# A change to a kernel

A Trainium2 kernel in raw Bass. Each change is traced through the code before it is run; then its result is given, and at the end why.

## The inputs

From the reference program:

~~~python
D_MODEL = 1024
BATCH = 1
SEQ = 512
DEPTH = 2
HG_HEADS = 4
HG_DIM = 128
HG_WIDTH = HG_HEADS * HG_DIM
HG_CHUNK = 64
NSA_HEADS = 8
NSA_KV_HEADS = 2
NSA_GROUP = NSA_HEADS // NSA_KV_HEADS
NSA_DIM = 64
NSA_WIDTH = NSA_HEADS * NSA_DIM
NSA_KV_WIDTH = NSA_KV_HEADS * NSA_DIM
CMP_LEN = 32
CMP_STRIDE = 16
CMP_HIDDEN = 256
SLC_LEN = 64
SLC_TOP = 16
SLC_QBLOCK = 32
WINDOW = 512
SWA_QBLOCK = 128
N_BRANCH = 3
MIX_WIDTH = HG_WIDTH + NSA_WIDTH
D_FF = ((8 * D_MODEL + 3 * 256 - 1) // (3 * 256)) * 256
ROPE_THETA = 10000.0
RMS_EPS = 1e-6
NEG = -1e30
FORCED_SCORE = 1e9
IN_SPLITS = (HG_WIDTH, HG_WIDTH, HG_WIDTH, HG_WIDTH, NSA_WIDTH,
             NSA_KV_WIDTH, NSA_KV_WIDTH, NSA_KV_WIDTH, NSA_KV_WIDTH, NSA_KV_WIDTH, NSA_KV_WIDTH,
             NSA_HEADS * N_BRANCH)
IN_WIDTH = sum(IN_SPLITS)
IN_SPLIT_POINTS = tuple(int(v) for v in np.cumsum(IN_SPLITS)[:-1])
DEPTH_2 = 1
HEAD_DIM = 64
FOX_HEADS = 8
FOX_WIDTH = FOX_HEADS * HEAD_DIM
DIFF_HEADS = 4
def setup_inputs(seed=0):
    out = dict(first_inputs(seed))
    for name, value in second_inputs(seed + 1).items():
        if name != "x":
            out[name + "_2"] = value
    return out
def setup_inputs(seed=0):
    import zlib
    import numpy as np
    out = dict(_drawn_inputs(seed))
    spreads = {}
    factors = {'hg_lb_logits': 5.621,
     'q_gain': 4.261,
     'k_gain': 4.115,
     'cmp_pe_k': 3.168,
     'g_mix_2': 3.455,
     'b_fgate_2': 4.58,
     'lambda_q2_2': 3.255,
     'lambda_k2_2': 8.0,
     'g_diff_sub_2': 7.875,
     'g_cross_2': 8.0,
     'g_mem_2': 8.0,
     'g_ffn_2': 2.915,
     'b_group_2': 8.0,
     'b_expert_2': 8.0,
     'g_final_2': 2.757}
    for name, (base, spread) in spreads.items():
        noise = np.random.default_rng([zlib.crc32(name.encode()), seed]).standard_normal(out[name].shape)
        drawn = base * np.exp(spread * noise) if base else spread * noise
        out[name] = __import__('jax').numpy.asarray(drawn.astype(out[name].dtype))
    for name, factor in factors.items():
        out[name] = (out[name] * factor).astype(out[name].dtype)
    return out
~~~

## The kernel

This version passes the check below. Parts that the changes do not touch are left out, as marked.

~~~python
from contextlib import ExitStack
import numpy as np
import concourse.bass as bass
from concourse import mybir
F32 = mybir.dt.float32
F32R = mybir.dt.float32r
BF16 = mybir.dt.bfloat16
I32 = mybir.dt.int32
ALU = mybir.AluOpType
ACT = mybir.ActivationFunctionType
AX = mybir.AxisListType
P = 128
T = 512
D = 1024
KO = D // P
QT = T // P
DEPTH = 2
HEADS = 8
CMP_N = (T - 32) // 16 + 1
FF = 2816
FFC = FF // P
RING = 4
MEM = 256
NEXP = 32
# ... lines 25 to 32 left out
T_WO = 34
T_FFI = 42
T_FFO = 86
T_LAYER = 108
# ... lines 37 to 39 left out
C_MIX, C_FFN, C_GN, C_QG, C_KG, C_PE, C_LB, NCOL = 0, 8, 16, 17, 18, 21, 85, 93
ARENA = 20480
# ... lines 42 to 50 left out
TWO_PI = 2 * np.pi
ROPES = 7
# ... lines 53 to 59 stand in the diff
    evac=20,
    f=4, ln=4, kd=4, kqexp=4, ediff=4, eexp=4, e=4, gram=16, at=16, qk=4,
    vh=4, vn=2,
    stat=ROPES, rrstd=ROPES, qn=ROPES, rot=ROPES, rope=ROPES,
    gatem=1, gate=1, gatet=1, gates=1,
    kz=1, dbuild=2, hid=2, kc=1, kce=1, vc=1, vcc=1,
# ... lines 66 to 73 stand in the diff
          w_gate, w_up, w_down, hm_dram, y_dram, out):
    ctx = ExitStack()
    with ctx:
        def sb(name, shape, dt=F32):
            return ctx.enter_context(nc.sbuf_tensor(name, shape, dt))
        PS = ctx.enter_context(nc.psum_tensor("PS", [P, 8, 512], F32))
        xT = sb("xT", [P, KO, T])
        def aliased(dt, *shapes):
            with ExitStack() as scope:
                return [scope.enter_context(nc.sbuf_tensor(name, shape, dt)) for name, shape in shapes]
        xh, xl = aliased(F32R, ("xh", [P, KO, T]), ("xl", [P, KO, T]))
        xraw = sb("xraw", [P, 2 * KO * T])
        xn = xraw[:, 0:KO * T].rearrange("p (a b) -> p a b", b=T)
        xr = xraw[:, KO * T:].rearrange("p (a b) -> p a b", b=T)
# ... lines 88 to 93 left out
        lcol = sb("lcol", [P, NCOL])
# ... lines 95 to 99 left out
        eps = sb("eps", [P, 4])
        grp = eps[:, 2:4]
        sq2 = sb("sq2", [P, 2, T])
        lnb = sb("lnb", [P, T])
        cos, sin = tabs[:, 0:T], tabs[:, T:2 * T]
        ones_d, ones_h, ones_64, rotm, ident = (mats[:, i * P:i * P + P] for i in range(5))
        valid0 = mats[:, 5 * P:5 * P + 1]
# ... lines 107 to 109 left out
        arena = sb("arena", [P, ARENA])
        def at_(off, *shape):
            n = int(np.prod(shape))
            assert off + n <= ARENA, (off, n)
            v = arena[:, off:off + n]
            if len(shape) == 2:
                v = v.rearrange("p (a b) -> p a b", b=shape[1])
            elif len(shape) == 3:
                v = v.rearrange("p (a b c) -> p a b c", b=shape[1], c=shape[2])
            elif len(shape) == 4:
                v = v.rearrange("p (a b c d) -> p a b c d", b=shape[1], c=shape[2], d=shape[3])
            return v
        kT = at_(3584, 4, T)
        qT = at_(5632, 4, T)
        mixT = at_(3584, 8, T)
# ... lines 125 to 131 left out
        VC = at_(19968, 2, 4, 64)
        E = at_(0, LEVELS, T)
        craw = at_(18944, 2, T)
# ... lines 135 to 140 stand in the diff
        memn = at_(12288, KO, MEM)
        merged = sga[:, 0:8, :]
        LOADED = dict(G=8192, U=12288, D=16384)
# ... lines 144 to 148 left out
        def low(w, k):
            return arena_r[:, LOADED[w] + 1024 * k:LOADED[w] + 1024 * k + 1024]
# ... lines 151 to 158 left out
        ftmp = sb("ftmp", [P, 2, T])
# ... lines 160 to 164 left out
        gtmp = sb("gtmp", [P, 8 * P])
        xs, = aliased(F32R, ("xs", [P, 2, 2, T]))
# ... lines 167 to 169 left out
        rstd = rrs[:, 0, :]
# ... lines 171 to 173 left out
        DB = ekb[:, :, :].rearrange("p (v a) (g s) -> p v a g s", a=2, g=2)
# ... lines 175 to 177 left out
        Lt = sb("Lt", [P, 2, 24])
        Rc = sb("Rc", [P, 24])
        gates = sb("gates", [P, QT, 24])
        oa = qg
        mixtok = ftmp[:, 0, :]
# ... lines 183 to 185 left out
        sems = {k: ctx.enter_context(nc.semaphore(k)) for k in EV}
# ... lines 187 to 191 left out
        a_ch = ctx.enter_context(nc.semaphore("a_ch"))
        v_ch = ctx.enter_context(nc.semaphore("v_ch"))
# ... lines 194 to 224 left out
        MS = {k: ctx.enter_context(nc.semaphore("m_" + k)) for k in (
            "go", "gx", "gy", "lgT", "lgs", "tr", "te", "hd", "lg", "rq", "rp", "A", "rk", "ro", "oh",
            "tb", "ti", "xt", "xea", "xev", "sl", "hm", "ht", "he", "hl", "yea", "yev", "gf", "fa", "fs", "ff",
            "useG", "useU", "useD", "highG", "highU", "highD", "lowG", "lowU", "lowD")}
        MS.update({k: [ctx.enter_context(nc.semaphore(f"m_{k}{u}")) for u in range(n)]
                   for k, n in (("xg", 2), ("wG", 2), ("wU", 2), ("wD", 2), ("yd", 2), ("yg", QT))})
        def lin(i, u, mult=1, c=0):
# ... lines 232 to 246 left out
        def nth(name, l, n):
            return l * EV[name] + (n + CREDIT.get(name, 0))
        def nsa_items():
# ... lines 250 to 263 stand in the diff
                        n = P * (qt + 1)
                        sc = [(0, n, qr[:, h % 4, q], kz[:, br, g, 0:n]), (n - P, n, ident_b, causal_b)]
# ... lines 266 to 279 stand in the diff
            sc = [(0, n, q, kk)] + list(extra) + [(n - P, n, ident_b, causal_b)]
            return dict(kind=kind, n=n, sc=sc, nb=qt + 1, pv=pv, L=L)
        def block2_items():
            items = []
            for qt in range(QT):
                qs, n = slice(qt * P, qt * P + P), P * (qt + 1)
                this = []
                for h in range(8):
                    half = slice(64 * (h % 2), 64 * (h % 2) + 64)
                    pv = [(PS[:, 5, 64 * h:64 * h + 64], kb, fv[:, kb, 64 * h:64 * h + 64], kb == 0, kb == qt)
# ... lines 290 to 292 left out
                for i in range(4):
                    for c in range(2):
                        half = slice(64 * c, 64 * c + 64)
                        pv = [(PS[:, 6 + c, P * i:P * i + P], kb, dv[:, kb, P * i:P * i + P], kb == 0, kb == qt)
# ... lines 297 to 309 left out
        def cross_items(k0, t0):
            items = []
            for qt in range(QT):
                this = []
# ... lines 314 to 326 left out
        def number(items, k0=0, t0=0):
# ... lines 328 to 346 left out
        NSA = nsa_items()
        BL2 = block2_items()
        CROSS = cross_items(64, 72)
        LAG_T, LAG_V = 3, 4
        block = ctx.enter_context(nc.Block())
        @block.sync
        def _(sp):
# ... lines 354 to 366 left out
            sp.dma_start(par[:, 0:M_END], par_in).then_inc(sems["b_in"], 16)
            sp.dma_start(gtmp[:, 0:T].bitcast(I32), pos_in).then_inc(sems["b_in"], 16)
            sp.dma_start(memn[:, :, :], memT_in).then_inc(sems["b_in"], 16)
            load_tiles(PARAMS2_AT, NTILES)
            sp.wait_ge(sems["xs"], nth("xs", DEPTH, 8))
# ... lines 372 to 381 stand in the diff
                    if prev != "first":
                        load("D", i, u - 1, expert(-1))
# ... lines 384 to 427 left out
                                        ).then_inc(sems["split"], 1)
            def unsplit(base, t):
                pool.wait_ge(slot[t % RING], base * (16 // RING) + 16 * (t // RING + 1))
                pool.wait_ge(sems["split"], base + t)
                pool.sem_inc(sems["whi"], 1)
                pool.sem_inc(sems["split"], 1)
# ... lines 434 to 503 left out
        def _(act_e):
            def ln_exp_tables():
                if tables["set"] != "ln exp":
                    act_e.preload_act_table_set("natural_log_exp_and_others")
                tables["set"] = "ln exp"
            tables = {"set": None}
            def norm_rstd(l, n, hn, m, src=xT, w=T, bank=0):
                ln_exp_tables()
                for c in range(KO):
# ... lines 513 to 516 left out
                        act_e.wait_ge(sems["sqsum"], nth("sqsum", l, i - 1))
                    nc.scalar.activation(sq2[:, c % 2, 0:w], src[:, c, :], ACT.Square).then_inc(sems["sq"], 1)
                act_e.wait_ge(sems["sqsum"], nth("sqsum", l, 8 * n + 8))
                nc.scalar.activation(lnb[:, 0:w], PS[:, bank, 0:w], ACT.Ln, bias=eps[:, 0:1]).then_inc(a_ch, 1)
                act_e.wait_ge(a_ch, a_step())
                nc.scalar.activation(rstd[:, 0:w], lnb[:, 0:w], ACT.Exp, scale=-0.5).then_inc(sems["rstd"], 1)
                if m is not None:
# ... lines 524 to 529 stand in the diff
                return ch["base"] + ch["n"]
            def head_squares(l, h):
                if h >= 2:
                    act_e.wait_ge(sems["hst"], nth("hst", l, h - 1))
                nc.scalar.activation(sq2[:, h % 2, :], mixT[:, h, :], ACT.Square).then_inc(sems["hsq"], 1)
# ... lines 535 to 540 left out
            def evac(l, t):
# ... lines 542 to 552 left out
                    ins = rope_evac(l, t - 12, src, T)
                else:
# ... lines 555 to 561 stand in the diff
                elif kind == "feat":
                    evac(l, i)
# ... lines 564 to 609 left out
                                         ACT.Identity).then_inc(sems["gates"], 1)
                elif kind == "kz":
                    act_e.wait_ge(sems["rope"], nth("rope", l, 6))
                    act_e.wait_ge(sems["tile"], nth("tile", l, T_V + 2))
                    for br in range(2):
                        for g in range(2):
                            ins = nc.scalar.activation(kz[:, br, g, :], kr[:, br, :], ACT.Identity,
                                                       scale=grp[:, g:g + 1])
# ... lines 618 to 635 left out
                elif kind == "hn":
# ... lines 637 to 647 left out
                    nc.scalar.activation(lnb[:, :], PS[:, 2 + i % 2, :], ACT.Ln, bias=eps[:, 0:1]).then_inc(a_ch, 1)
                    act_e.wait_ge(a_ch, a_step())
                    nc.scalar.activation(rrs[:, i % 2, :], lnb[:, :], ACT.Exp, scale=-0.5).then_inc(sems["hrs"], 1)
                elif kind == "attention":
                    attend(l, NSA)
# ... lines 653 to 661 stand in the diff
            def step2(kind, i):
                l = DEPTH
                if kind == "norm":
# ... lines 665 to 733 left out
                        act_e.wait_ge(sems["tr"], nth("tr", l, it["t3"] + 1))
                        if it["sum3"]:
                            act_e.wait_ge(sems["pt"], nth("pt", l, it["t3"] + 1))
# ... lines 737 to 824 left out
            for qt in range(QT):
# ... lines 826 to 829 left out
                nc.scalar.activation(small[:, 4 + qt:5 + qt], small[:, qt:qt + 1], ACT.Ln, scale=1.0 / D,
                                           bias=eps[:, 0:1]).then_inc(a_ch, 1)
# ... lines 832 to 835 left out
        def _(v):
            ch = {"base": 0, "n": 0}
            def v_step():
                ch["n"] += 1
                return ch["base"] + ch["n"]
            def low_parts(l, m):
                for c in range(KO):
# ... lines 843 to 859 stand in the diff
                    low_parts(l, i)
                elif kind == "gate_h":
                    v.wait_ge(sems["evac"], nth("evac", l, i + 1))
                    nc.vector.tensor_scalar(ftmp[:, i % 2, :], kT[:, i, :], lcol[:, C_LB + 4 + i:C_LB + 5 + i],
                                                  lcol[:, C_LB + i:C_LB + i + 1], ALU.mult, ALU.add).then_inc(v_ch, 1)
# ... lines 865 to 932 left out
                elif kind == "dbuild":
                    v.wait_ge(sems["evac"], nth("evac", l, 19 + i))
                    for part in range(2):
                        for g in range(2):
                            for hf in range(2):
# ... lines 938 to 940 left out
                                dst = DB[64 * hf:64 * hf + 64, i, part, g, :].rearrange("p (s j) -> p s j", j=8)
# ... lines 942 to 969 left out
                elif kind == "hn":
                    v.wait_ge(sems["hrs"], nth("hrs", l, i + 1))
                    nc.vector.scalar_tensor_tensor(out=mixT[:, i, :], in0=mixT[:, i, :],
                                                         scalar=lcol[:, C_GN:C_GN + 1], in1=rrs[:, i % 2, :],
                                                         op0=ALU.mult, op1=ALU.mult).then_inc(v_ch, 1)
                    v.wait_ge(v_ch, v_step())
# ... lines 976 to 995 stand in the diff
                            v.wait_ge(sems["tile"], l * T_LAYER + j * 2 + (T_FFO + u - 1 + RING))
                            nc.vector.tensor_copy(xs[:, u, 0, :], act[:, j * 2 + u, :]).then_inc(sems["xsh"], 1)
                            v.wait_ge(sems["xsh"], l * FFC + j * 2 + (u + 1))
                            nc.vector.tensor_tensor(xs[:, u, 1, :], act[:, j * 2 + u, :], xs[:, u, 0, :], ALU.subtract
                                                    ).then_inc(sems["xs"], 1)
                    residual(l, 1, T_FFO + FFC)
            def step2(kind, i):
                l = DEPTH
                if kind == "norm":
                    n = NORMS2[i][0]
                    v.wait_ge(sems["rstd"], nth("rstd", l, n + 1))
                    for c in range(KO):
                        g = (M_MIX, M_MEM, M_CROSS, M_FFN)[i] + c
                        buf, src, w = (xr, xT, T) if i in (0, 2) else (memn, memn, MEM) if i == 1 else (xn, xT, T)
                        nc.vector.scalar_tensor_tensor(out=buf[:, c, :], in0=src[:, c, :], scalar=par[:, g:g + 1],
                                                       in1=rstd[:, 0:w], op0=ALU.mult, op1=ALU.mult
                                                       ).then_inc(sems["xr" if i in (0, 2) else "xn"], 1)
# ... lines 1013 to 1101 left out
                        v.wait_ge(sems["pt"], nth("pt", l, 72 + 20))
# ... lines 1103 to 1105 left out
            def by_head(x, d):
                return x.rearrange("p (h d) -> p h d", d=d)
# ... lines 1108 to 1116 left out
                nc.vector.sem_inc(sems["mixtok"], 1)
# ... lines 1118 to 1121 left out
                ins.then_inc(sems["ofree"], 1)
                v.wait_ge(sems["ofree"], nth("ofree", l, qt + 1))
# ... lines 1124 to 1132 left out
                                        ).then_inc(sems["mixtok"], 1)
                v.wait_ge(sems["mixtok"], nth("mixtok", l, 2 * qt + 2))
            def cross_combine(l, qt):
                nc.vector.reciprocal(Rc[:, 0:4], Lt[:, qt % 2, 0:4]).then_inc(v_ch, 1)
                v.wait_ge(v_ch, v_step())
                nc.vector.tensor_tensor(by_head(ftmp[:, 0, 0:256], 64), by_head(PS[:, 5, 0:256], 64),
                                              Rc[:, 0:4].unsqueeze(2).broadcast_to([P, 4, 64]), ALU.mult
                                              ).then_inc(v_ch, 1)
# ... lines 1141 to 1181 stand in the diff
                    if it and it["kind"] != "mix":
                        k = it["k"]
                        v.wait_ge(sems["sc"], nth("sc", l, k + 1))
# ... lines 1185 to 1188 left out
                                v.wait_ge(sems["tr"], nth("tr", l, it["t3"] + 1))
# ... lines 1190 to 1202 left out
                        v.wait_ge(sems["tr"], nth("tr", l, t + 1))
                        if "pv2" in it:
                            v.wait_ge(sems["pv"], nth("pv", l, it["pv2"] + 1))
# ... lines 1206 to 1219 left out
                                ins = nc.vector.tensor_copy(it["dst"], src)
                        else:
                            if it["kind"] == "cmp":
                                nc.vector.tensor_reduce(it["L"], Pr[it["k"] % 3][:, 0:P].rearrange(
                                    "p (h n) -> p h n", n=32), AX.X, ALU.add)
                            ins = nc.vector.tensor_copy(PTs[t % 2][:, 0:n], PS[:, 3 + t % 2, 0:n])
                        ins.then_inc(sems["pt"], 1)
                    it = items[s - LAG_V] if 0 <= s - LAG_V < len(items) else None
                    if it and "last" in it:
                        v.wait_ge(sems["pv"], nth("pv", l, it["k"] + 1))
                        if it["t"] >= 0:
                            v.wait_ge(sems["pt"], nth("pt", l, it["t"] + 1))
# ... lines 1232 to 1501 left out
        def _(pe):
            mm = nc.tensor.matmul
            def mm3(out, a, b, start, stop):
                mm(out, a[0], b[0], start=start, stop=False)
                mm(out, a[0], b[1], start=False, stop=False)
                return mm(out, a[1], b[0], start=False, stop=stop)
            def weights(t, cols):
                return whi[:, t % 2, cols], wlo[:, t % RING, cols]
            def feature_major(l, out, t, wait, wait_low=None):
                if wait is None:
                    for c in range(KO):
                        ins = mm3(out, weights(t, slice(c * P, c * P + P)), (xh[:, c, :], xl[:, c, :]),
                                  start=(c == 0), stop=(c == 7))
                    return ins
                for c in range(KO):
                    pe.wait_ge(sems["xh"], nth("xh", l, wait + c + 1))
                    for w in weights(t, slice(c * P, c * P + P)):
                        mm(out, w, xh[:, c, :], start=(c == 0 and w.name == whi.name), stop=False)
                for c in range(KO):
                    pe.wait_ge(sems["xn"], nth("xn", l, (wait if wait_low is None else wait_low) + c + 1))
# ... lines 1522 to 1528 stand in the diff
                    t = tile_of(i)
                    pe.wait_ge(sems["split"], nth("split", l, t + 1))
                    pe.wait_ge(sems["evac"], nth("evac", l, i - 1))
                    feature_major(l, PS[:, i % 2, :], t, 0 if i == 0 else None).then_inc(sems["tile"], 1)
# ... lines 1533 to 1535 left out
                    pe.wait_ge(sems["split"], nth("split", l, T_HI + i + 1))
# ... lines 1537 to 1545 left out
                    pe.wait_ge(sems["split"], nth("split", l, T_V + i + 1))
# ... lines 1547 to 1599 left out
                        pe.wait_ge(sems["gates"], nth("gates", l, 1))
# ... lines 1601 to 1604 left out
                            pe.wait_ge(sems["split"], nth("split", l, t + 1))
# ... lines 1606 to 1667 left out
                elif kind == "attention":
# ... lines 1669 to 1674 left out
                    pe.wait_ge(sems["rope"], nth("rope", l, 7))
                    attend(l, NSA)
# ... lines 1677 to 1694 stand in the diff
                        for u in range(4):
                            t = T_FFO + 1 + u
                            pe.wait_ge(sems["split"], l * T_LAYER + j * 4 + (t + 1))
                            pe.wait_ge(sems["xs"], l * EV["xs"] + j * 4 + (8 + 2 + u))
                            kouter(l, None, t, 9 + u, False, False)
                    kouter(l, T_FFO + FFC - 1, T_FFO + FFC - 1, 8 + FFC - 1, False, (l + 1, 0))
            def step2(kind, i):
# ... lines 1702 to 1710 left out
                    pe.wait_ge(sems["split"], nth("split", l, t + 1))
# ... lines 1712 to 1714 left out
                            pe.wait_ge(sems["xn"], nth("xn", l, 8 + c + 1))
# ... lines 1716 to 1731 left out
                        pe.wait_ge(sems["xn"], nth("xn", l, 16))
# ... lines 1733 to 1735 left out
                        pe.wait_ge(sems["split"], nth("split", l, t0 + q + 1))
# ... lines 1737 to 1763 left out
                    pe.wait_ge(sems["pt"], nth("pt", l, 72))
                    pe.wait_ge(sems["p"], nth("p", l, 64))
                    for c in range(8):
                        pe.wait_ge(sems["split"], nth("split", l, B_AB + c + 1))
# ... lines 1768 to 1774 left out
                elif kind == "kouter":
                    if i == 0:
                        pe.wait_ge(sems["ofree"], nth("ofree", l, 4))
                        for k in range(8):
                            kouter(l, B_WO + k, B_WO + k, k, k == 0, k == 7 and (l, 2))
                    else:
                        pe.wait_ge(sems["p"], nth("p", l, 80))
                        pe.wait_ge(sems["pt"], nth("pt", l, 72 + 20))
                        pe.wait_ge(sems["ofree"], nth("ofree", l, 8))
                        for k in range(2):
                            kouter(l, B_CO + k, B_CO + k, 8 + k, k == 0, k == 1 and (l, 3))
            def square_sum(l, n, c, bank=0, w=T):
# ... lines 1787 to 1806 stand in the diff
                    if it and it["kind"] != "mix":
                        k = it["k"]
# ... lines 1809 to 1811 left out
                            pe.wait_ge(sems["pt"], nth("pt", l, 72))
# ... lines 1813 to 1815 left out
                        ins.then_inc(sems["sc"], 1)
                    it = items[s - LAG_T] if 0 <= s - LAG_T < len(items) else None
                    if it:
                        t = it["t"]
# ... lines 1820 to 1835 stand in the diff
                        if it.get("first", 0):
                            pe.wait_ge(sems["ofree"], nth("ofree", l, it["first"]))
                        for o, b, rhs, start, stop in it["pv"]:
                            ins = mm(o, PTs[it["t"] % 2][:, b * P:b * P + P], rhs, start=start, stop=stop)
                        ins.then_inc(sems["pv"], 1)
# ... lines 1841 to 1852 left out
                pe.wait_ge(sems["xn"], nth("xn", DEPTH, 24 + c + 1))
# ... lines 1854 to 1962 left out
STEPS2 = (
# ... lines 1964 to 1969 left out
    + [("attention", 0), ("merge", 0), ("kouter", 0), ("norm", 2), ("feat", 34), ("feat", 35), ("cross", 0),
       ("kouter", 1), ("norm", 3)])
EARLY = 5
# ... lines 1973 to 1979 stand in the diff
    out = np.zeros((NTILES, P, 1024), np.float32)
    for l in range(DEPTH):
# ... lines 1982 to 2052 left out
        for j, br in enumerate((1, 2, 0)):
# ... lines 2054 to 2059 left out
def misc_weights(a):
    out = np.zeros((P, DEPTH, MISC), np.float32)
    for l in range(DEPTH):
        out[:, l, 0:192] = lhs_tile(a["w_in"][l][:, 3328:3352]).reshape(P, 192)
# ... lines 2064 to 2069 stand in the diff
    ang = np.arange(T, dtype=np.float32)[None, :] * freqs[np.arange(P) % half][:, None]
    p = np.arange(P)
# ... lines 2072 to 2090 left out
    for qt in range(QT):
# ... lines 2092 to 2101 left out
def kernel(**inputs):
# ... lines 2103 to 2107 left out
    arrays = {
# ... lines 2109 to 2114 left out
        "par_in": block2_params(a),
        "sel_in": np.ascontiguousarray(np.broadcast_to((np.arange(P)[:, None, None] == np.arange(8)[None, :, None]),
# ... lines 2117 to 2123 stand in the diff
           for k, x in arrays.items()}
    hm_dram = nc.dram_tensor("hm_dram", (T, D), F32, kind="Internal").ap()
# ... lines 2126 to 2130 left out
~~~

## The check

Each version is built for the chip and then run in the instruction-level simulator with its race detector on. The run must end, and the outputs must be finite and agree with the reference within bounds. A version can fail by a data race, a semaphore race, a deadlock, NaN or inf, wrong values, a read of memory that it has not written, or a refusal by the build. The simulator fills memory that was never written with NaN and refuses most reads of bytes that still belong to an earlier tile. The race detector takes semaphore waits and drains, with what follows from them, as order. Queue order serves between TensorE's matmuls and transposes, except in the row-tile case below; on another engine it does not order a compute instruction's write after an earlier compute instruction's read, whatever the distance. It also counts as data races, when nothing orders them, two engines on one PSUM bank and 32-partition quadrant, reads included; two matmuls from different row tiles of one tiling mode into one bank and quadrant; and two Pool instructions in which different Q7 cores both read or both write the same 16 partitions, the cores being counted from each operand's start partition. A wait on an engine's compute instruction covers its earlier compute instructions. Most reads of SBUF or PSUM bytes last written under another tensor's name are refused, padding included.

## Change 1, to the kernel above

~~~diff
--- before.py
+++ after.py
@@ -53,7 +53,7 @@
 EV = dict(
     tile=T_LAYER,
     whi=T_LAYER, split=T_LAYER,
-    sq=16, sqsum=16, rstd=2, xr=16, xh=16, xn=16,
+    sq=16, sqsum=9, rstd=2, xr=8, xh=16, xn=16,
     xs=30, xsh=FFC,
     res=14, h=16,
     params=2,
@@ -66,8 +66,8 @@
     ket=3, kec=3, osum=4, oc=4, ds=3, s=3,
     hsq=4, hst=4, hrs=4, hn=4,
     sc=72, mx=72, p=72, tr=76, pt=76, pv=72,
-    ofree=4, mixtok=4,
-    silu=FFC, act=FFC,
+    ofree=12, mixtok=4,
+    silu=FFC, act=FFC, scaled=2 * FFC, sqadd=1,
     b_in=0, sel=0, trig=0, trigs=0, fl=0, fls=0, nck=0, lam=0, lams=0, fv=0, dv=0, cv=0, mrg=0, ms=0, msr=0)
 CREDIT = dict(tile=RING, evac=2, rrstd=1, rope=1, h=8, act=2)
 def build(nc, ring_w, xT_in, cols_in, misc_in, tabs_in, masks_in, par_in, sel_in, pos_in, memT_in, gfin_in,
@@ -135,6 +135,7 @@
         keT = at_(7680, 3, 4, P)
         Sst = at_(7680 + 1536, 4, P)
         act = at_(0, FFC, T)
+        sq8 = at_(7168, KO, T)
         fq, fk, fv = at_(0, 4, T), at_(2048, 4, T), at_(4096, 4, T)
         dq, dk, dv = at_(6144, 4, T), at_(8192, 4, T), at_(10240, 4, T)
         sga = at_(12288, 16, T)
@@ -250,14 +251,14 @@
             items = []
             for qt in range(QT):
                 q = slice(qt * P, qt * P + P)
-                this = []
+                cmp, full = [], ([], [])
                 for g in range(2):
                     half = slice(64 * g, 64 * g + 64)
                     sc = [(0, P, ident_b, maskb[:, 2 * P + qt * P:3 * P + qt * P])]
                     for j in range(4):
                         sc.append((32 * j, 32 * j + CMP_N, qr[half, j, q], kcr[half, 0:CMP_N]))
                     pv = [(PS[:, 7, 256 * g:256 * g + 256], 0, VC[:, g].rearrange("p j d -> p (j d)"), True, True)]
-                    this.append(dict(kind="cmp", n=P, sc=sc, nb=1, pv=pv, L=Lt[:, qt % 2, 4 * g:4 * g + 4]))
+                    cmp.append(dict(kind="cmp", n=P, sc=sc, nb=1, pv=pv, L=Lt[:, qt % 2, 4 * g:4 * g + 4]))
                 for br in range(2):
                     for h in range(HEADS):
                         g = h // 4
@@ -266,14 +267,17 @@
                         pv = [(PS[:, 5 + br, 64 * h:64 * h + 64], kb,
                                Vn[:, kb, 128 * br + 64 * g:128 * br + 64 * g + 64], kb == 0, kb == qt)
                               for kb in range(qt + 1)]
-                        this.append(dict(kind="full", n=n, sc=sc, nb=qt + 1, pv=pv,
-                                         L=Lt[:, qt % 2, 8 + 8 * br + h:9 + 8 * br + h]))
-                this[0]["first"] = qt
-                this[-1]["last"] = qt
+                        full[br].append(dict(kind="full", n=n, sc=sc, nb=qt + 1, pv=pv,
+                                             L=Lt[:, qt % 2, 8 + 8 * br + h:9 + 8 * br + h]))
+                for j, part in enumerate((full[0], cmp, full[1])):
+                    part[0]["first"] = max(3 * (qt - 1) + j + 1, 0) if qt else 0
+                    part[-1]["last"] = qt, j
+                this = full[0] + cmp + full[1]
                 mix = dict(kind="mix", mixn=qt, nb=4, src=mixtok,
                            dst=mixT[:, 4:8, (qt - 1) * P:qt * P])
                 items += this[:7] + ([mix] if qt else []) + this[7:]
-            items += [None, dict(kind="mix", mixn=QT, nb=4, src=mixtok, dst=mixT[:, 4:8, (QT - 1) * P:QT * P])]
+            items += [None, dict(kind="mix", mixn=QT, nb=4, src=mixtok, late=True,
+                                 dst=mixT[:, 4:8, (QT - 1) * P:QT * P])]
             return number(items)
         def causal_item(kind, qt, q, kk, pv, L, extra=()):
             n = P * (qt + 1)
@@ -372,10 +376,9 @@
             def load(w, i, u, e):
                 for h in range(2):
                     sp.wait_ge(MS["use" + w], lin(i, u, 2, h - 1))
-                    src = {"G": w_gate, "U": w_up, "D": w_down}[w][e].rearrange("(k p) n -> p k n", p=P)
-                    n, lo = src.shape[1] // 2, LOADED[w] + 2048 * h
-                    sp.dma_start(arena[:, lo:lo + 2048].rearrange("p (k n) -> p k n", k=n), src[:, n * h:n * h + n, :]
-                                 ).then_inc(MS["w" + w][h], 16)
+                    src = {"G": w_gate, "U": w_up, "D": w_down}[w][e]
+                    lo = LOADED[w] + 2048 * h
+                    sp.dma_start(arena[:, lo:lo + 2048], src[:, 2048 * h:2048 * h + 2048]).then_inc(MS["w" + w][h], 16)
             def feed(i, u, expert, prev, next_):
                 if prev:
                     load("U", i, u, expert(0))
@@ -524,6 +527,17 @@
                     for c in range(KO):
                         act_e.wait_ge(sems["xr"], nth("xr", l, 8 * m + c + 1))
                         nc.scalar.activation(xh[:, c, :], xr[:, c, :], ACT.Identity).then_inc(sems["xh"], 1)
+            def late_norm(l):
+                ln_exp_tables()
+                for c in range(KO):
+                    act_e.wait_ge(sems["h"], nth("h", l, c + 1))
+                    nc.scalar.activation(xh[:, c, :], xT[:, c, :], ACT.Identity, scale=lcol[:, C_FFN + c:C_FFN + c + 1]
+                                         ).then_inc(sems["xh"], 1)
+                    nc.scalar.activation(sq8[:, c, :], xT[:, c, :], ACT.Square).then_inc(sems["sq"], 1)
+                act_e.wait_ge(sems["sqsum"], nth("sqsum", l, 9))
+                nc.scalar.activation(lnb[:, :], PS[:, 4, :], ACT.Ln, bias=eps[:, 0:1]).then_inc(a_ch, 1)
+                act_e.wait_ge(a_ch, a_step())
+                nc.scalar.activation(rstd[:, :], lnb[:, :], ACT.Exp, scale=-0.5).then_inc(sems["rstd"], 1)
             ch = {"base": 0, "n": 0}
             def a_step():
                 ch["n"] += 1
@@ -555,7 +569,9 @@
                     ins = nc.scalar.activation(craw[:, t - 18, :], src, ACT.Identity)
                 ins.then_inc(sems["evac"], 1)
             def step(l, kind, i):
-                if kind == "norm":
+                if kind == "norm" and i == 1:
+                    late_norm(l)
+                elif kind == "norm":
                     norm_rstd(l, i, i, i)
                     if i == 0:
                         act_e.wait_ge(sems["params"], nth("params", l, 2))
@@ -653,9 +669,9 @@
                 elif kind == "ffn":
                     def body(j):
                         for u in range(2):
-                            act_e.wait_ge(sems["tile"], l * T_LAYER + j * 4 + (T_FFI + 2 * u + 1 + RING))
+                            act_e.wait_ge(sems["scaled"], l * (2 * FFC) + j * 4 + (2 * u + 1))
                             act_e.wait_ge(sems["act"], l * FFC + j * 2 + (u + 1))
-                            nc.scalar.activation(sq2[:, u, :], PS[:, 2 * u, :], ACT.Silu).then_inc(sems["silu"], 1)
+                            nc.scalar.activation(sq2[:, u, :], ftmp[:, u, :], ACT.Silu).then_inc(sems["silu"], 1)
                     tables["set"] = None
                     with act_e.Fori(0, FFC // 2) as j:
                         body(j)
@@ -843,17 +859,26 @@
                     v.wait_ge(sems["xh"], nth("xh", l, 8 * m + c + 1))
                     nc.vector.tensor_tensor(xl[:, c, :], xr[:, c, :], xh[:, c, :], ALU.subtract
                                             ).then_inc(sems["xn"], 1)
-            def stream(l, k, tile, value):
+            def stream(l, k, tile, value, buf=None):
+                buf = k % 2 if buf is None else buf
                 v.wait_ge(sems["tile"], tile)
-                nc.vector.tensor_copy(xs[:, k % 2, 0, :], value).then_inc(v_ch, 1)
+                nc.vector.tensor_copy(xs[:, buf, 0, :], value).then_inc(v_ch, 1)
                 v.wait_ge(v_ch, v_step())
-                nc.vector.tensor_tensor(xs[:, k % 2, 1, :], value, xs[:, k % 2, 0, :], ALU.subtract
+                nc.vector.tensor_tensor(xs[:, buf, 1, :], value, xs[:, buf, 0, :], ALU.subtract
                                         ).then_inc(sems["xs"], 1)
             def step(l, kind, i):
-                if kind == "norm":
+                if kind == "norm" and i == 1:
+                    v.wait_ge(sems["sq"], nth("sq", l, 16))
+                    for c in range(1, KO):
+                        ins = nc.vector.tensor_tensor(sq8[:, 0, :], sq8[:, 0, :], sq8[:, c, :], ALU.add)
+                        if c < KO - 1:
+                            ins.then_inc(v_ch, 1)
+                            v.wait_ge(v_ch, v_step())
+                    ins.then_inc(sems["sqadd"], 1)
+                elif kind == "norm":
                     v.wait_ge(sems["rstd"], nth("rstd", l, i + 1))
                     for c in range(KO):
-                        g = (C_MIX if i == 0 else C_FFN) + c
+                        g = C_MIX + c
                         nc.vector.scalar_tensor_tensor(out=xr[:, c, :], in0=xT[:, c, :], scalar=lcol[:, g:g + 1],
                                                        in1=rstd[:, :], op0=ALU.mult, op1=ALU.mult
                                                        ).then_inc(sems["xr"], 1)
@@ -976,20 +1001,28 @@
                     nc.vector.tensor_tensor(mixT[:, i, :], mixT[:, i, :], sgT[:, i, :], ALU.mult
                                             ).then_inc(sems["hn"], 1)
                 elif kind == "attention":
+                    stream(l, 0, nth("tile", l, T_WO - 1), mixT[:, 0, :], 1)
                     attend(l, NSA, nsa_combine)
                 elif kind == "wout":
                     v.wait_ge(sems["pt"], nth("pt", l, EV["pt"]))
                     v.wait_ge(sems["mixtok"], nth("mixtok", l, 4))
-                    for k in range(8):
-                        stream(l, k, nth("tile", l, T_WO + k - 1), mixT[:, k, :])
-                    residual(l, 0, T_WO + 8)
+                    for k in range(1, 8):
+                        stream(l, k, nth("tile", l, T_WO + k - 1), mixT[:, k, :], (k + 1) % 2)
+                    residual(l, 0, T_WO + 8, (8, lcol[:, C_FFN:C_FFN + KO]))
                 elif kind == "ffn":
                     with v.Fori(0, FFC // 2) as j:
+                        v.wait_ge(sems["rstd"], nth("rstd", l, 2))
                         for u in range(2):
+                            v.wait_ge(sems["tile"], l * T_LAYER + j * 4 + (T_FFI + 2 * u + 1 + RING))
+                            nc.vector.tensor_tensor(ftmp[:, u, :], PS[:, 2 * u, :], rstd, ALU.mult
+                                                    ).then_inc(sems["scaled"], 1)
+                            v.wait_ge(sems["tile"], l * T_LAYER + j * 4 + (T_FFI + 2 * u + 2 + RING))
+                            nc.vector.tensor_tensor(gtmp[:, T * u:T * u + T], PS[:, 2 * u + 1, :], rstd, ALU.mult
+                                                    ).then_inc(sems["scaled"], 1)
+                            v.wait_ge(sems["scaled"], l * (2 * FFC) + j * 4 + (2 * u + 2))
                             v.wait_ge(sems["silu"], l * FFC + j * 2 + (u + 1))
-                            v.wait_ge(sems["tile"], l * T_LAYER + j * 4 + (T_FFI + 2 * u + 2 + RING))
-                            nc.vector.tensor_tensor(act[:, j * 2 + u, :], sq2[:, u, :], PS[:, 2 * u + 1, :], ALU.mult
-                                                    ).then_inc(sems["act"], 1)
+                            nc.vector.tensor_tensor(act[:, j * 2 + u, :], sq2[:, u, :], gtmp[:, T * u:T * u + T],
+                                                    ALU.mult).then_inc(sems["act"], 1)
                     with v.Fori(0, FFC // 2) as j:
                         v.wait_ge(sems["act"], nth("act", l, FFC))
                         for u in range(2):
@@ -1141,41 +1174,46 @@
                 v.wait_ge(v_ch, v_step())
                 nc.vector.sem_inc(sems["mixtok"], 1)
                 nc.vector.sem_inc(sems["ofree"], 1)
-            def residual(l, n, last_tile):
+            def residual(l, n, last_tile, late=None):
+                def low(c):
+                    v.wait_ge(sems["xh"], nth("xh", l, late[0] + c + 1))
+                    nc.vector.scalar_tensor_tensor(out=xl[:, c, :], in0=xT[:, c, :], scalar=late[1][:, c:c + 1],
+                                                   in1=xh[:, c, :], op0=ALU.mult, op1=ALU.subtract
+                                                   ).then_inc(sems["xn"], 1)
                 for c in range(KO):
                     if c < 7:
                         v.wait_ge(sems["res"], nth("res", l, 7 * n + c + 1))
                     else:
                         v.wait_ge(sems["tile"], nth("tile", l, last_tile))
                     nc.vector.tensor_tensor(xT[:, c, :], xT[:, c, :], PS[:, c, :], ALU.add).then_inc(sems["h"], 1)
-            def nsa_combine(l, qt):
-                if qt:
-                    v.wait_ge(sems["mixtok"], nth("mixtok", l, qt))
-                nc.vector.reciprocal(Rc[:, :], Lt[:, qt % 2, :]).then_inc(v_ch, 1)
+                    if late and c >= 2:
+                        low(c - 2)
+                if late:
+                    low(6)
+                    low(7)
+            def nsa_combine(l, last):
+                qt, part = last
+                b, bank = ((1, 5), (0, 7), (2, 6))[part]
+                h = slice(8 * b, 8 * b + 8)
+                nc.vector.reciprocal(Rc[:, h], Lt[:, qt % 2, h]).then_inc(v_ch, 1)
                 v.wait_ge(v_ch, v_step())
-                nc.vector.tensor_tensor(Rc[:, :].rearrange("p (b h) -> p b h", b=3),
-                                              Rc[:, :].rearrange("p (b h) -> p b h", b=3),
-                                              gates[:, qt, :].rearrange("p (h b) -> p b h", b=3), ALU.mult
-                                              ).then_inc(v_ch, 1)
+                nc.vector.tensor_tensor(Rc[:, h], Rc[:, h], gates[:, qt, :].rearrange("p (h b) -> p b h", b=3)[:, b, :],
+                                        ALU.mult).then_inc(v_ch, 1)
                 v.wait_ge(v_ch, v_step())
-                if qt == 0:
-                    nc.vector.tensor_scalar(Rc[:, 0:8], Rc[:, 0:8], valid0, None, ALU.mult).then_inc(v_ch, 1)
+                if part == 1 and qt == 0:
+                    nc.vector.tensor_scalar(Rc[:, h], Rc[:, h], valid0, None, ALU.mult).then_inc(v_ch, 1)
                     v.wait_ge(v_ch, v_step())
-                def r(b):
-                    return Rc[:, 8 * b:8 * b + 8].unsqueeze(2).broadcast_to([P, 8, 64])
-                def o(bank):
-                    return PS[:, bank, :].rearrange("p (h d) -> p h d", d=64)
-                def w(x):
-                    return x.rearrange("p (h d) -> p h d", d=64)
-                nc.vector.tensor_tensor(w(oa[:, 0, :]), o(5), r(1), ALU.mult)
-                nc.vector.tensor_tensor(w(oa[:, 1, :]), o(6), r(2), ALU.mult).then_inc(v_ch, 1)
-                v.wait_ge(v_ch, v_step())
-                nc.vector.tensor_tensor(oa[:, 0, :], oa[:, 0, :], oa[:, 1, :], ALU.add).then_inc(v_ch, 1)
-                v.wait_ge(v_ch, v_step())
-                ins = nc.vector.tensor_tensor(w(oa[:, 1, :]), o(7), r(0), ALU.mult)
-                ins.then_inc(sems["ofree"], 1)
-                v.wait_ge(sems["ofree"], l * 4 + (qt + 1))
-                nc.vector.tensor_tensor(mixtok, oa[:, 0, :], oa[:, 1, :], ALU.add).then_inc(sems["mixtok"], 1)
+                nc.vector.tensor_tensor(by_head(oa[:, min(part, 1), :], 64), by_head(PS[:, bank, :], 64),
+                                        Rc[:, h].unsqueeze(2).broadcast_to([P, 8, 64]), ALU.mult
+                                        ).then_inc(sems["ofree"], 1)
+                v.wait_ge(sems["ofree"], l * 12 + (3 * qt + part + 1))
+                if part == 1:
+                    nc.vector.tensor_tensor(oa[:, 0, :], oa[:, 0, :], oa[:, 1, :], ALU.add).then_inc(v_ch, 1)
+                    v.wait_ge(v_ch, v_step())
+                if part == 2:
+                    if qt:
+                        v.wait_ge(sems["mixtok"], nth("mixtok", l, qt))
+                    nc.vector.tensor_tensor(mixtok, oa[:, 0, :], oa[:, 1, :], ALU.add).then_inc(sems["mixtok"], 1)
             def attend(l, items, combine):
                 for s in range(len(items) + LAG_V):
                     it = items[s] if s < len(items) else None
@@ -1522,7 +1560,7 @@
                     ins = mm(out, whi[:, t % 2, c * P:c * P + P], xl[:, c, :], start=False, stop=(c == 7))
                 return ins
             def step(l, kind, i):
-                if kind == "norm":
+                if kind == "norm" and i == 0:
                     for c in range(EARLY, KO):
                         square_sum(l, i, c)
                 elif kind == "feat":
@@ -1677,18 +1715,29 @@
                 elif kind == "wout":
                     pe.wait_ge(sems["hn"], nth("hn", l, 4))
                     pe.wait_ge(sems["p"], nth("p", l, EV["p"]))
+                    pe.wait_ge(sems["pt"], nth("pt", l, EV["pt"] - 1))
+                    kouter(l, T_WO, T_WO, 0, True, False, range(4), 1)
+                    turn_mix(l, NSA[-1])
+                    pe.wait_ge(sems["ofree"], nth("ofree", l, 12))
+                    kouter(l, T_WO, T_WO, 0, True, False, range(5, 8), 1)
                     pe.wait_ge(sems["pt"], nth("pt", l, EV["pt"]))
-                    pe.wait_ge(sems["ofree"], nth("ofree", l, 4))
-                    for k in range(8):
-                        kouter(l, T_WO + k, T_WO + k, k, k == 0, k == 7 and (l, 1))
+                    kouter(l, T_WO, T_WO, 0, True, False, (4,), 1).then_inc(sems["tile"], 1)
+                    for k in range(1, 8):
+                        kouter(l, T_WO + k, T_WO + k, k, False, k == 7, buf=(k + 1) % 2)
                 elif kind == "ffn":
-                    with pe.Fori(0, FFC // 2) as j:
+                    for u in range(4):
+                        pe.wait_ge(sems["split"], nth("split", l, T_FFI + u + 1))
+                        feature_major(l, PS[:, u, :], T_FFI + u, 8 if u == 0 else None).then_inc(sems["tile"], 1)
+                        if u == 1:
+                            pe.wait_ge(sems["sqadd"], nth("sqadd", l, 1))
+                            mm(PS[:, 4, :], ones_d, sq8[:, 0, :], start=True, stop=True).then_inc(sems["sqsum"], 1)
+                    with pe.Fori(1, FFC // 2) as j:
                         for u in range(4):
                             t = T_FFI + u
                             pe.wait_ge(sems["split"], l * T_LAYER + j * 4 + (t + 1))
                             if u % 2 == 0:
                                 pe.wait_ge(sems["act"], l * FFC + j * 2 + (u // 2 + 1))
-                            feature_major(l, PS[:, u, :], t, 8 if u == 0 else None).then_inc(sems["tile"], 1)
+                            feature_major(l, PS[:, u, :], t, None).then_inc(sems["tile"], 1)
                     pe.wait_ge(sems["act"], nth("act", l, FFC))
                     kouter(l, T_FFO, T_FFO, 8, True, False)
                     with pe.Fori(0, 5) as j:
@@ -1787,20 +1836,29 @@
                 pe.wait_ge(sems["sq"], nth("sq", l, 8 * n + c + 1))
                 mm(PS[:, bank, 0:w], ones_d, sq2[:, c % 2, 0:w], start=(c == 0), stop=(c == 7)
                    ).then_inc(sems["sqsum"], 1)
-            def kouter(l, wait_t, t, k, first, last):
+            def kouter(l, wait_t, t, k, first, last, chunks=range(8), buf=None):
                 if wait_t is not None:
                     pe.wait_ge(sems["split"], nth("split", l, wait_t + 1))
                     pe.wait_ge(sems["xs"], nth("xs", l, k + 1))
-                for c in range(8):
-                    ins = mm3(PS[:, c, :], weights(t, slice(c * P, c * P + P)),
-                              (xs[:, k % 2, 0, :], xs[:, k % 2, 1, :]),
+                buf = k % 2 if buf is None else buf
+                for c in chunks:
+                    ins = mm3(PS[:, c, :], weights(t, slice(c * P, c * P + P)), (xs[:, buf, 0, :], xs[:, buf, 1, :]),
                               start=first, stop=bool(last))
+                    if len(chunks) < 8:
+                        continue
                     if c == 7:
                         ins.then_inc(sems["tile"], 1)
                     elif last:
                         ins.then_inc(sems["res"], 1)
-                    if last and c >= KO - EARLY:
+                    if isinstance(last, tuple) and c >= KO - EARLY:
                         square_sum(*last, c - (KO - EARLY))
+                return ins
+            def turn_mix(l, it):
+                t = it["t"]
+                pe.wait_ge(sems["mixtok"], nth("mixtok", l, it["mixn"]))
+                for b in range(it["nb"]):
+                    ins = nc.tensor.transpose(PS[:, 3 + t % 2, b * P:b * P + P], it["src"][:, b * P:b * P + P], ident)
+                ins.then_inc(sems["tr"], 1)
             def attend(l, items):
                 for s in range(len(items) + LAG_V):
                     it = items[s] if s < len(items) else None
@@ -1820,16 +1878,14 @@
                         if t >= 2:
                             pe.wait_ge(sems["pt"], nth("pt", l, t - 1))
                         if it["kind"] == "mix":
-                            pe.wait_ge(sems["mixtok"], nth("mixtok", l, it["mixn"]))
-                            for b in range(it["nb"]):
-                                ins = nc.tensor.transpose(PS[:, 3 + t % 2, b * P:b * P + P],
-                                                          it["src"][:, b * P:b * P + P], ident)
+                            if "late" not in it:
+                                turn_mix(l, it)
                         else:
                             pe.wait_ge(sems["p"], nth("p", l, it["k"] + 1))
                             for b in range(it["nb"]):
                                 ins = nc.tensor.transpose(PS[:, 3 + t % 2, b * P:b * P + P],
                                                           Pr[it["k"] % 3][:, b * P:b * P + P], ident)
-                        ins.then_inc(sems["tr"], 1)
+                            ins.then_inc(sems["tr"], 1)
                     it = items[s - LAG_V] if 0 <= s - LAG_V < len(items) else None
                     if it and it["kind"] != "mix":
                         pe.wait_ge(sems["pt"], nth("pt", l, it["t"] + 1))
@@ -1973,7 +2029,7 @@
 PARAMS2_AT = 204
 DECAYED_AT = [7, 9, 13, 13, 17, 17, 20, 20]
 A_CH = 2 + ROPES + 4
-V_CH = 61 + 2 + 8
+V_CH = 61 + 2 + 8 + 12 + 6
 def lhs_tile(w):
     return w.reshape(KO, P, -1).transpose(1, 0, 2)
 def ring_tiles(a):
@@ -2064,6 +2120,9 @@
         out[:, l, 192:320] = a["cmp_w2_k"][l].reshape(2, P, 64).transpose(1, 0, 2).reshape(P, P)
         out[:, l, 320:448] = a["cmp_w2_v"][l].reshape(2, P, 64).transpose(1, 0, 2).reshape(P, P)
     return out
+def expert_rows(w):
+    n = w.shape[1] // P
+    return np.ascontiguousarray(w.reshape(NEXP, n, P, -1).transpose(0, 2, 1, 3)).reshape(NEXP, P, 4096)
 def constants():
     half = 32
     freqs = (np.float32(10000.0) ** (-np.arange(half, dtype=np.float32) / np.float32(half))).astype(np.float32)
@@ -2117,7 +2176,8 @@
                                                        (P, 8, P))).astype(np.float32),
         "pos_in": np.ascontiguousarray(np.broadcast_to(a["positions_2"], (P, T))).astype(np.int32),
         "gfin_in": np.ascontiguousarray(np.broadcast_to(a["g_final_2"], (P, D))),
-        "w_gate": a["w_exp_gate_2"][0], "w_up": a["w_exp_up_2"][0], "w_down": a["w_exp_down_2"][0],
+        "w_gate": expert_rows(a["w_exp_gate_2"][0]), "w_up": expert_rows(a["w_exp_up_2"][0]),
+        "w_down": expert_rows(a["w_exp_down_2"][0]),
         "memT_in": np.ascontiguousarray(a["mem_2"][0].T.reshape(KO, P, MEM).transpose(1, 0, 2)),
     }
     aps = {k: nc.dram_tensor(k, x.shape, mybir.dt.from_np(x.dtype), kind="ExternalInput").ap()
~~~

### Trace

1. The diff, hunk by hunk.
- EV: `sqsum` 9, `xr` 8, `ofree` 12, new `scaled`, `sqadd`.
- `sq8` at arena 7168.
- NSA items reordered to full[0], cmp, full[1]; `first`/`last` per part; last mix marked `late`.
- Expert load from pre-permuted rows.
- ACT `late_norm`; SiLU reads `ftmp`.
- DVE: `stream` gains `buf`; norm 1 sums `sq8`; `stream` 0 moves before attention; FFN scales through `ftmp`, `gtmp`.
- `residual` builds `xl`; `nsa_combine` runs in three parts.
- PE: `wout` k=0 split by chunks; FFN j=0 peeled; `kouter`, `turn_mix`, late mix skipped.
- `V_CH` +18; `expert_rows`.

2. Counts per layer. `sqsum` is 8 from norm 0 plus one from `mm(PS[:, 4, :], ones_d, ...)`, total 9. `xr` comes from norm 0 only, 8. `xh` and `xn` are 8+8. `ofree` is 4·3=12. `scaled` is 4 per trip, 11 trips, 44 = 2·22. `v_ch`: the old combine made 4·4+1=17 steps, the new one (2+3+2)·4+1=29, so +12; the `sq8` sum signals c=1..6, so +6. This matches `12 + 6`. ACT's late norm keeps one `a_ch` step. Each count agrees.

3. Item order and banks. br 0 has L columns 8:16 and bank 5; the combine's part 0 is (1, 5). cmp uses 0:8, bank 7, part 1; br 1 uses 16:24, bank 6, part 2. At qt=1, `first` is 1, 2, 3; at qt=3 it is 7, 8, 9. Each wait names the `ofree` of the same bank one qt earlier, so no bank is overwritten before its combine.

4. Can `oa` or `mixtok` be overwritten under a read? Part 0 of the next qt writes `oa[:, 0]` after its own `v_ch` waits, which cover the earlier `mixtok` add. Part 1 waits `ofree` before adding. Part 2 writes `oa[:, 1]` after the `v_ch` wait of part 1. For `mixtok`, the mix of qt-1 sits seven items into qt, and DVE has waited on its `tr` before part 2 of qt. `Rc[:, h]` is read by the multiply whose `ofree` is waited on. Ordered.

5. The early stream: `stream(l, 0, nth("tile", l, T_WO - 1), mixT[:, 0, :], 1)`. `mixT[:, 0]` was written by hn 0; hn 1..3 each wait on a later `v_ch`, covering it. Buffers then go 1 for k=0, 0 for k=1, 1 for k=2, up to 0 for k=7, and PE uses `(k + 1) % 2`. k=2 waits for tile T_WO+1, the consumption of k=0. FFN k=8 takes buffer 0 after a wait covering all earlier tiles. Which names share the bytes of `xs` is left out; the printed lines show no conflict.

6. Does the late mix deadlock? Last items: full at N-3, None, mix at N-1. DVE combines the last full at s=N+1, signals `mixtok` 4, and at s=N+2 waits for `tr` 76. PE leaves attention, waits `pt` 75, `p` 72, `xs` 1, writes banks 0..3, then `turn_mix`. t=75 gives bank 3+75%2=4. `pt` cannot exceed 75 before that transpose, so the wait is exact and covers t=74 (bank 3) and t=73 (bank 4). Chunks 5..7 wait `ofree` 12; chunk 4 waits `pt` 76. `xs` 1 was signalled before DVE's attention. There is no cycle. Partial calls skip increments by `len(chunks) < 8`; one `tile` increment is attached by hand.

7. Residual and late norm. `h` has credit 8, so `nth("h", l, c + 1)` is 16l+8+c+1, the c-th residual. ACT then writes `xh`, DVE's `low(c)` waits that `xh` and writes `xl` = x·g − xh. `xr` shares bytes with `xl`, but nothing reads `xr` here. PE's tile into bank 0 waits `xh` 9, after DVE read bank 0; banks 1..4 come after every `h`. `isinstance(last, tuple)` keeps the `True` of k=7 from entering `square_sum`.

8. Does `sq8` overlap live data? It spans 7168..11264; `mixT` ends at 7680, so `mixT[:, 7]` overlaps `sq8[:, 0]`. Its last read is stream k=7, before the first `h` on DVE, which ACT awaits. `act` ends at 11264 and reaches 7168 at chunk 14 (j=7), after PE's `ones_d` matmul. All of it is one tensor, `arena`. The sums wait `sq` 16 and chain through `v_ch`.

9. FFN trips. At j=0 DVE waits tiles 1 and 2, writes `ftmp[0]` and `gtmp[0:512]`, ACT waits `scaled` 1, DVE waits `scaled` 2 and `silu` 1. At j=1 PE waits `act` at 3 counting credit 2, thus act chunk 0 done, so banks 0 and 1 have been read; at u=2 it waits 4, chunk 1. At j=10 these are 21 and 22. DVE's rewrite of `ftmp` and `gtmp` follows the tile, hence the old reads. ACT reads bank 4 for Ln while PE writes banks 2 and 3; bank 4 is next written after `act` reaches 22. `gtmp` holds 1024 columns, two halves of 512. Operands are legal: one PSUM input each.

10. SP also writes `gtmp` with `pos_in` before the last-layer work ends. Could it meet the new use? The DMA stands before `load_tiles(PARAMS2_AT, NTILES)`, PARAMS2_AT=204; the preceding load is in left-out lines. If tiles below 204 are issued first, tile 203 needs the slot of tile 199, local tile 91, past T_FFO=86. PE reaches that only after `act` 22, so `gtmp` is finished. The printed constant supports order.

11. Expert rows: the old slice took `src.shape[1]`, the k axis, in halves; 4 k-blocks of 512 (or 2 of 1024) make 2048 columns. The new transpose (0,2,1,3) flattened gives the same bytes. Values: scaling by `rstd` after the matmul equals normalizing before it.

12. Forecast: no fault follows from the printed lines. The riskiest access is bank 4, shared by `turn_mix` and k=0, closed by the `pt` wait at `EV["pt"]`; next is `gtmp` against the position DMA, resting on tile 204. A residual doubt is the aliasing of `xs` during attention. A pass is expected.

Verdict before the run: it passes the check (chance of passing: 77 in 100).

### Result

The version passed the check. It also gave the right result on a Trainium2 chip.

## Why change 1 passed

A near version failed with a data race:

~~~text
RaceCondition: Single-core race (core 0)
READ(gtmp) without proper synchronization with prior op WRITE(gtmp) which is DVE instruction #478, but this READ is only synchronized with DVE instructions through #477.
Prior Instruction I-5313 : DVE TensorTensor wait:S[tile]>=R[DVE_tmp_5310] out=[dt.float32@gtmp_set:[[1024, 128], [1, 512]]] in=[dt.float32@PS_set+512:[[4096, 128], [1, 512]], dt.float32@rrs_set:[[1024, 128], [1, 512]]] op=AluOpType.mult 
Current Instruction I-5323 : DVE TensorTensor out=[dt.float32@arena_set:R[DVE_tmp_5328][[20480, 128], [1, 512]]] in=[dt.float32@sq2_set:[[1024, 128], [1, 512]], dt.float32@gtmp_set:[[1024, 128], [1, 512]]] op=AluOpType.mult  update:S[act]++1
~~~

From that version to this one:

~~~diff
--- before.py
+++ after.py
@@ -68,5 +68,5 @@
     sc=72, mx=72, p=72, tr=76, pt=76, pv=72,
     ofree=12, mixtok=4,
-    silu=FFC, act=FFC, scaled=FFC, sqadd=1,
+    silu=FFC, act=FFC, scaled=2 * FFC, sqadd=1,
     b_in=0, sel=0, trig=0, trigs=0, fl=0, fls=0, nck=0, lam=0, lams=0, fv=0, dv=0, cv=0, mrg=0, ms=0, msr=0)
 CREDIT = dict(tile=RING, evac=2, rrstd=1, rope=1, h=8, act=2)
@@ -670,5 +670,5 @@
                     def body(j):
                         for u in range(2):
-                            act_e.wait_ge(sems["scaled"], l * FFC + j * 2 + (u + 1))
+                            act_e.wait_ge(sems["scaled"], l * (2 * FFC) + j * 4 + (2 * u + 1))
                             act_e.wait_ge(sems["act"], l * FFC + j * 2 + (u + 1))
                             nc.scalar.activation(sq2[:, u, :], ftmp[:, u, :], ACT.Silu).then_inc(sems["silu"], 1)
@@ -1018,5 +1018,7 @@
                                                     ).then_inc(sems["scaled"], 1)
                             v.wait_ge(sems["tile"], l * T_LAYER + j * 4 + (T_FFI + 2 * u + 2 + RING))
-                            nc.vector.tensor_tensor(gtmp[:, T * u:T * u + T], PS[:, 2 * u + 1, :], rstd, ALU.mult)
+                            nc.vector.tensor_tensor(gtmp[:, T * u:T * u + T], PS[:, 2 * u + 1, :], rstd, ALU.mult
+                                                    ).then_inc(sems["scaled"], 1)
+                            v.wait_ge(sems["scaled"], l * (2 * FFC) + j * 4 + (2 * u + 2))
                             v.wait_ge(sems["silu"], l * FFC + j * 2 + (u + 1))
                             nc.vector.tensor_tensor(act[:, j * 2 + u, :], sq2[:, u, :], gtmp[:, T * u:T * u + T],
~~~

The place most easily broken is the same-engine hand-over of `gtmp` on DVE. The product `PS[:, 2 * u + 1, :]` times `rstd` is written to `gtmp[:, T * u:T * u + T]`, and a later DVE instruction reads it to form `act`. Queue order does not cover this: the Trainium skill's VectorE page says the DRAIN does not make a same-engine read-after-write safe. What holds it is the second `.then_inc(sems["scaled"], 1)` with `v.wait_ge(sems["scaled"], l * (2 * FFC) + j * 4 + (2 * u + 2))`. Four increments per trip over 11 trips give 44 = 2·22, and for j=0 the waits ask 2 and 4.

The near version had neither. Its I-5313 reads `PS_set+512`, bank 1, and writes `gtmp` with no update; I-5323 reads `gtmp` and signals `act`. Its wait on `silu` reaches back, through ACT's wait on `scaled`, only to the preceding `ftmp` product, which fits "only synchronized with DVE instructions through #477" while the `gtmp` write is #478. ACT's wait moves to `j * 4 + (2 * u + 1)`, the `ftmp` product's count in the doubled numbering.

The trace in hindsight. The forecast was right. Step 9 holds the deciding place: it lists "DVE waits `scaled` 2 and `silu` 1" before the `act` product, but never says that this wait closes the read of `gtmp` after its write; step 12 ranks bank 4 riskiest instead. Step 3 is right in "At qt=1, `first` is 1, 2, 3; at qt=3 it is 7, 8, 9": `max(3 * (qt - 1) + j + 1, 0)` gives those numbers. Step 2's 29 combine steps and +12, and its +6, recount correctly. Steps 5 and 10 rested on left-out lines, the aliasing of `xs` and the load order before tile 204; the pass settles both for the checker, and the chip run gave the right result.

To carry over. When a change puts a scratch tile between two DVE instructions, check that the writer or a later DVE compute instruction signals and that the reader waits for that count, or that an explicit drain stands between them; a wait that returns through another engine covers only what that engine had waited for.
